# A change to a kernel

A Trainium2 kernel in Tile for eight cores. Each change is traced through the code before it is run; then its result is given, and at the end why.

## The inputs

From the reference program:

~~~python
D_MODEL = 1024
BATCH = 1
SEQ = 2048
DEPTH = 1
HEAD_DIM = 64
A_HEADS = D_MODEL // 128
B_HEADS = D_MODEL // 256
C_HEADS = D_MODEL // 256
A_DIM = A_HEADS * HEAD_DIM
B_DIM = B_HEADS * HEAD_DIM
C_DIM = C_HEADS * HEAD_DIM
D_MIX = A_DIM + B_DIM + C_DIM
IN_SPLITS = (A_DIM, A_DIM, A_DIM, A_HEADS, 2 * B_DIM, B_DIM, B_HEADS, B_HEADS, B_DIM, C_DIM, C_DIM, C_DIM, C_DIM)
IN_WIDTH = 3 * A_DIM + A_HEADS + 4 * B_DIM + 2 * B_HEADS + 4 * C_DIM
Q_BLOCK = 128
MLSTM_CHUNK = 64
HGRN_CHUNK = 16
MLSTM_CONV = 4
FFN_CONV = 3
D_FF = ((8 * D_MODEL // 3 + 255) // 256) * 256
EPS = 1e-6
kernel_name = "hymba_fox_mlstm_hgrn2_trunk"
_drawn_inputs = setup_float32
def setup_float32(seed: int = 0) -> dict:
    key = jax.random.key(0)
    ks = jax.random.split(key, 16)
    f32 = jnp.float32
    nrm = lambda k, shape, s: jax.random.normal(k, shape, f32) * s
    gate_offsets = jnp.concatenate([
        jnp.zeros((3 * A_DIM,), f32), jnp.linspace(1.0, 4.0, A_HEADS, dtype=f32),
        jnp.zeros((3 * B_DIM + B_HEADS,), f32), jnp.linspace(3.0, 6.0, B_HEADS, dtype=f32),
        jnp.zeros((B_DIM + 4 * C_DIM,), f32)])
    return {
        "x": nrm(ks[0], (BATCH, SEQ, D_MODEL), 1.0),
        "lb_logits": nrm(ks[1], (DEPTH, C_DIM), 0.5),
        "norm_mix_g": 1.0 + nrm(ks[2], (DEPTH, D_MODEL), 0.02),
        "w_in": nrm(ks[3], (DEPTH, D_MODEL, IN_WIDTH), D_MODEL ** -0.5),
        "b_in": nrm(ks[4], (DEPTH, IN_WIDTH), 0.02) + gate_offsets,
        "a_q_g": 1.0 + nrm(ks[5], (DEPTH, HEAD_DIM), 0.02),
        "a_k_g": 1.0 + nrm(ks[6], (DEPTH, HEAD_DIM), 0.02),
        "b_conv_w": nrm(ks[7], (DEPTH, MLSTM_CONV, 2 * B_DIM), MLSTM_CONV ** -0.5),
        "out_g": 1.0 + nrm(ks[8], (DEPTH, D_MIX), 0.02),
        "w_out": nrm(ks[9], (DEPTH, D_MIX, D_MODEL), D_MIX ** -0.5),
        "norm_ffn_g": 1.0 + nrm(ks[10], (DEPTH, D_MODEL), 0.02),
        "w_up": nrm(ks[11], (DEPTH, D_MODEL, 2 * D_FF), D_MODEL ** -0.5),
        "ffn_conv_w": nrm(ks[12], (DEPTH, FFN_CONV, 2 * D_FF), FFN_CONV ** -0.5),
        "ffn_conv_b": nrm(ks[13], (DEPTH, 2 * D_FF), 0.02),
        "w_down": nrm(ks[14], (DEPTH, D_FF, D_MODEL), D_FF ** -0.5),
    }
def setup_float32(seed=0):
    import zlib
    import numpy as np
    out = dict(_drawn_inputs(seed))
    spreads = {}
    factors = {'a_q_g': 5.271, 'a_k_g': 5.204, 'out_g': 4.353, 'norm_ffn_g': 4.767, 'ffn_conv_b': 4.729}
    for name, (base, spread) in spreads.items():
        noise = np.random.default_rng([zlib.crc32(name.encode()), seed]).standard_normal(out[name].shape)
        drawn = base * np.exp(spread * noise) if base else spread * noise
        out[name] = __import__('jax').numpy.asarray(drawn.astype(out[name].dtype))
    for name, factor in factors.items():
        out[name] = (out[name] * factor).astype(out[name].dtype)
    return out
def setup_inputs():
    return {k: jnp.asarray(v).astype(jnp.bfloat16) for k, v in setup_float32(0).items()}
~~~

## The kernel

This version passes the check below. Parts that the changes do not touch are left out, as marked.

~~~python
import concourse.bass as bass
import concourse.tile as tile
from concourse import mybir
from concourse.kernels.custom_comms.mesh import (
    tile_mesh_allgather_device,
    tile_mesh_alltoall_device,
)
BF = mybir.dt.bfloat16
HF = mybir.dt.float16
F32 = mybir.dt.float32
ALU = mybir.AluOpType
ACTF = mybir.ActivationFunctionType
AX = mybir.AxisListType
# ... lines 14 to 19 left out
def kernel(tc, ins, outs):
    nc = tc.nc
    V, S, G, T, SY = nc.vector, nc.scalar, nc.gpsimd, nc.tensor, nc.sync
# ... lines 23 to 26 left out
    with (
        tc.tile_pool(name="wbig", bufs=1) as wp,
        tc.tile_pool(name="cst", bufs=1) as cp,
        tc.tile_pool(name="per", bufs=1) as ap,
        tc.tile_pool(name="psB", bufs=2, space=bass.MemoryType.PSUM) as pB,
        tc.tile_pool(name="psC", bufs=1, space=bass.MemoryType.PSUM) as pC,
    ):
        pA_cm = tc.tile_pool(name="psA", bufs=2, space=bass.MemoryType.PSUM)
        pA = pA_cm.__enter__()
        rot_cm = tc.tile_pool(name="rot", bufs=2)
        rp = rot_cm.__enter__()
        att_cm = tc.tile_pool(name="att", bufs=1, side="right")
        tp = att_cm.__enter__()
# ... lines 40 to 46 left out
        def psB(dt=F32):
            n = 512 if dt == F32 else 1024
            t = pB.tile([128, n], dt, name="psb", tag="psb")
            return t
        def psC(tag):
            return pC.tile([128, 512], F32, name="psc" + tag, tag="psc" + tag)
        def act(out_, in_, f, **k):
            return S.activation(out_, in_, f, **k)
        def stt(out_, in0, sc, in1, op0, op1):
            return V.scalar_tensor_tensor(out=out_, in0=in0, scalar=sc, in1=in1, op0=op0, op1=op1)
        def ts(out_, in0, s1, s2, op0, op1=ALU.bypass, eng=None):
            return (eng or V).tensor_scalar(out=out_, in0=in0, scalar1=s1, scalar2=s2, op0=op0, op1=op1)
        def tt(out_, a, b, op, eng=None):
            return (eng or V).tensor_tensor(out=out_, in0=a, in1=b, op=op)
        def mm(o, l, r, start, stop):
            return T.matmul(o, l, r, start=start, stop=stop, skip_group_check=True)
# ... lines 63 to 73 left out
        S.dma_start(out=rowsA[0:8, :].rearrange("h (u d) -> h u d", u=2),
                    in_=b_in[0, 0:1024].rearrange("(u h d) -> h u d", u=2, h=8))
        S.dma_start(out=rowsA[8:16, :], in_=rowsof(ins["norm_mix_g"], 0, 1024))
        wA = wp.tile([128, 28800], BF, name="wA", tag="wA")
# ... lines 78 to 117 left out
        ident = cp.tile([128, 128], BF, name="ident")
        G.memset(ident[:], 0.0)
        G.affine_select(out=ident[:], in_=ident[:], compare_op=ALU.not_equal, fill=1.0, base=0,
                        pattern=[[-1, 128]], channel_multiplier=1)
        identf = cp.tile([128, 128], F32, name="identf")
        G.memset(identf[:], 0.0)
        G.affine_select(out=identf[:], in_=identf[:], compare_op=ALU.not_equal, fill=1.0, base=0,
                        pattern=[[-1, 128]], channel_multiplier=1)
# ... lines 126 to 133 left out
        epst = cp.tile([128, 1], F32, name="epst")
# ... lines 135 to 137 left out
        G.affine_select(out=mQK[:], in_=mQK[:], compare_op=ALU.is_ge, fill=NEG, base=0,
                        pattern=[[-1, 128]], channel_multiplier=1)
        mKQ = cp.tile([128, 128], BF, name="mKQ")
        G.memset(mKQ[:], 0.0)
        G.affine_select(out=mKQ[:], in_=mKQ[:], compare_op=ALU.is_ge, fill=NEG, base=0,
                        pattern=[[1, 128]], channel_multiplier=-1)
        triu = cp.tile([128, 128], F32, name="triu")
        G.affine_select(out=triu[:], in_=onesf[:], compare_op=ALU.is_ge, fill=0.0, base=0,
                        pattern=[[1, 128]], channel_multiplier=-1)
        tbl = cp.tile([128, 8, 8], F32, name="tbl")
        G.affine_select(out=tbl[:], in_=onesf[:, 0:64].rearrange("p (a b) -> p a b", a=8),
                        compare_op=ALU.is_gt, fill=0.0, base=0,
                        pattern=[[1, 8], [-1, 8]], channel_multiplier=0)
        mrow = cp.tile([128, 8], F32, name="mrow")
# ... lines 152 to 179 left out
        def tnorm(src, n, gcol, dst, pool, hook=None):
# ... lines 181 to 184 left out
            ps = psC("b")
# ... lines 186 to 213 left out
        for hp in range(4):
            ps = psA()
# ... lines 216 to 226 left out
            for j in range(2):
                h = hp * 2 + j
                stt(sndh[:, h, 0:256], ps[:, j * 512:j * 512 + 256], cv[:, h:h + 1], rs[:, j * 256:(j + 1) * 256],
                    ALU.add, ALU.mult)
        def logsig(o_, xin, shape, nm):
            a = rp.tile(shape, F32, name=nm + "a")
            m = rp.tile(shape, F32, name=nm + "m")
            act(a[:], xin, ACTF.Abs)
            act(a[:], a[:], ACTF.Exp, scale=-1.0)
            act(a[:], a[:], ACTF.Ln, bias=1.0)
            ts(m[:], xin, 0.0, None, ALU.min)
            tt(o_, m[:], a[:], ALU.subtract)
        zf = tp.tile([128, 2, 8], F32, name="zf")
        for rt in range(2):
            psv = psA()
            ps, pf = psv[:, 0:512], psv[:, 512:1024]
            for k in range(8):
                mm(ps, hT[:, k, 3 + rt * 128:131 + rt * 128], wg[1][:, k, 0:512], k == 0, k == 7)
            for k in range(8):
                mm(pf[:, 0:8], hT[:, k, 3 + rt * 128:131 + rt * 128], wg[1][:, k, 512:520], k == 0, k == 7)
            tt(snd[:, :, 256 + rt * 64:320 + rt * 64], ps.rearrange("p (h d) -> p h d", h=8),
               biasN[:, 0:512].rearrange("p (h d) -> p h d", h=8), ALU.add)
            tt(zf[:, rt, :], pf[:, 0:8], biasN[:, 512:520], ALU.add)
        lfa = tp.tile([128, 2, 8], F32, name="lfa")
        logsig(lfa.rearrange("p a b -> p (a b)"), zf[:].rearrange("p a b -> p (a b)"), [128, 16], "lga")
        V.tensor_copy(snd32[:, :, 192:194], lfa.rearrange("p t h -> p h t"))
        rcv32 = tp.tile([128, 8, 194], F32, name="rcv")
        rcv = rcv32[:].bitcast(BF)
        rcvh = rcv32[:].bitcast(HF)
        tile_mesh_alltoall_device(tc, rcv32[:], snd32[:], "R P S F -> S P R F", replica_groups=GROUPS)
        p0_cm.__exit__(None, None, None)
        bc_cm = tc.tile_pool(name="bc", bufs=1, reuse_waits="tile")
        bp = bc_cm.__enter__()
# ... lines 260 to 264 left out
        for li, m in enumerate(LV):
            cb = bp.tile([128, 128], BF, name=f"cb{m}", tag="cb", bufs=2)
            pat = [[-m, 128 // m], [0, m]] if m > 1 else [[-1, 128]]
            patn = [[m, 128 // m], [0, m]] if m > 1 else [[1, 128]]
            i_ = G.affine_select(out=cb[:], in_=ones[:], compare_op=ALU.is_ge, fill=0.0, base=0,
                            pattern=pat, channel_multiplier=1)
            tc.keep_in_program_order(i_)
            G.affine_select(out=cb[:], in_=cb[:], compare_op=ALU.is_ge, fill=0.0, base=m - 1,
                            pattern=patn, channel_multiplier=-1)
            tt(lmask[:, li, :], cbp[:], cb[:], ALU.subtract, eng=G)
            G.affine_select(out=lmask[:, li, :], in_=lmask[:, li, :], compare_op=ALU.is_gt, fill=0.0, base=0,
# ... lines 276 to 278 left out
        pQ_cm = tc.tile_pool(name="psQ", bufs=2, space=bass.MemoryType.PSUM, reuse_waits="tile")
        pQ = pQ_cm.__enter__()
        def psQ(tag):
            return pQ.tile([128, 512], F32, name="psq" + tag, tag="psq" + tag)
        gw = cp.tile([128, 8, 36], BF, name="gw")
        G.memset(gw[:], 0.0)
        G.tensor_copy(gw[:, :, 0:4], wg[2][:, :, 768:772])
        G.tensor_copy(gw[:, :, 32:36], wg[2][:, :, 772:776])
        zb = bp.tile([128, 4, 259], HF, name="zb")
        for j in range(4):
            ps = psB()
            for k in range(8):
                mm(ps[:, 0:259], wg[2][:, k, j * 128:(j + 1) * 128], hT[:, k, 0:259], k == 0, k == 7)
            act(zb[:, j, :], ps[:, 0:259], ACTF.Identity, bias=cv[:, 8 + j:9 + j])
        ts(zb[:, :, 0:3], zb[:, :, 0:3], flag, None, ALU.mult)
        pg = psB()
# ... lines 295 to 298 left out
        ts(giT[:], pg[0:4, 0:256], cv[0:4, 49:50], None, ALU.add)
        ts(gfT[:], pg[32:36, 0:256], cv[32:36, 49:50], None, ALU.add)
        dgw = bp.tile([128, 4, 4, 128], BF, name="dgw", tag="t4")
        for j in (2, 3, 0, 1):
            for tap in range(4):
                ts(dgw[:, j, tap, :], ident[:], cv[:, 32 + tap * 4 + j:33 + tap * 4 + j], None, ALU.mult, eng=G)
        qa = [tp.tile([128, 512], HF, name=f"qa{t}") for t in range(4)]
        ka = [tp.tile([128, 512], HF, name=f"ka{t}") for t in range(4)]
        va = tp.tile([128, 16, 65], BF, name="va")
        G.memset(va[:, :, 64:65], 1.0)
        V.tensor_copy(va[:, :, 0:64].rearrange("p (r t) d -> p r t d", t=2),
                      rcv[:, :, 256:384].rearrange("p r (t d) -> p r t d", t=2))
        lf = tp.tile([128, 16], F32, name="lf")
        ts(lf[:].rearrange("p (r t) -> p r t", t=2), rcv32[:, :, 192:194], 1.0 / 16, None, ALU.mult)
        pc_ = psQ("2")
        mm(pc_[:, 0:16], triu[:], lf[:], True, True)
        mm(pc_[:, 16:32], onesf[:], lf[:], True, True)
        tot = tp.tile([128, 17], F32, name="tot")
        V.memset(tot[:, 0:1], 0.0)
        totc = tp.tile([128, 16], F32, name="totc")
        V.tensor_copy(totc[:], pc_[:, 16:32])
        V.tensor_tensor_scan(out=tot[:, 1:17], data0=onesf[:, 0:16], data1=totc[:], initial=0.0,
                             op0=ALU.mult, op1=ALU.add)
        negc = tp.tile([128, 16], F32, name="negc")
        stt(negc[:], pc_[:, 0:16], -1.0, tot[:, 0:16], ALU.mult, ALU.subtract)
        csp = tp.tile([128, 16, 3], HF, name="csp")
        for i in range(3):
            V.tensor_copy(csp[:, :, i], negc[:])
            if i < 2:
                tt(negc[:], negc[:], csp[:, :, i], ALU.subtract)
        for t in range(4):
            V.memset(qa[t][64:128, :], 0.0)
            V.memset(ka[t][64:128, :], 0.0)
            V.memset(qa[t][96:99, :], 16.0)
            V.memset(ka[t][64:66, :], 16.0)
            r0, c0 = 4 * (t % 2), 128 * (t // 2)
            ts(qa[t][0:64, :].rearrange("p (r c) -> p r c", r=4), rcvh[0:64, r0:r0 + 4, c0:c0 + 128],
               cv[0:64, 48:49], 0.125, ALU.mult, ALU.mult)
            ts(ka[t][0:64, :].rearrange("p (r c) -> p r c", r=2), rcvh[64:128, 2 * t:2 * t + 2, 0:256],
               cv[64:128, 48:49], None, ALU.mult)
            pr = psQ("1")
            for b in range(4):
                mm(pr[96:99, b * 128:(b + 1) * 128], csp[:, t * 4 + b, :], ident[:], True, True)
            S.copy(ka[t][96:99, :], pr[96:99, 0:512])
        tc.no_sync_barrier()
        nmx = tp.tile([128, 16, 4], F32, name="nmx")
        V.memset(nmx[:], -NEG)
        mhl = tp.tile([128, 16, 2], HF, name="mhl")
        nm = tp.tile([128, 16], F32, name="nm")
        ys = [tp.tile([64, 8, 128], BF, name=f"ys{p}") for p in range(2)]
# ... lines 349 to 353 left out
        def rowmax(t):
            for b in range(4):
                L = (block(t, b) + 1) * 128
                for c in range(0, L, 512):
                    w = min(512, L - c)
                    diag = c + w == L
                    ps = psQ("1")
                    mm(ps[:, 0:w], qa[t][:, b * 128:(b + 1) * 128], ka[c // 512][:, 0:w], True, not diag)
                    if diag:
                        mm(ps[:, w - 128:w], ident[:], mQK[:], False, True)
                    V.tensor_reduce(out=nmx[:, t * 4 + b, c // 512:c // 512 + 1], in_=ps[:, 0:w], axis=AX.X,
                                    op=ALU.max, negate=True)
                    yield
            ib = slice(t * 4, t * 4 + 4)
            V.tensor_reduce(out=nm[:, ib], in_=nmx[:, ib, :], axis=AX.X, op=ALU.min)
            ts(nm[:, ib], nm[:, ib], 1.0 / 16, None, ALU.mult)
            V.tensor_copy(mhl[:, ib, 0], nm[:, ib])
            tt(mhl[:, ib, 1], nm[:, ib], mhl[:, ib, 0], ALU.subtract)
# ... lines 372 to 390 stand in the diff
            so = tp.tile([65, 512], BF, name="so")
            act(so[:], po[0:65, :], ACTF.Square, scale=sc65[:])
            pss = psQ("2")
            mm(pss[0:64, :], ones[0:65, 0:64], so[:], True, True)
            ry = tp.tile([64, 512], F32, name="ry")
            act(ry[:], pss[0:64, :], ACTF.Ln)
            act(ry[:], ry[:], ACTF.Exp, scale=-0.5)
            r0 = 4 * (t % 2)
            stt(ys[t // 2][:, r0:r0 + 4, :], po[0:64, :].rearrange("p (r c) -> p r c", r=4), cv[0:64, 50:51],
                ry[:].rearrange("p (r c) -> p r c", r=4), ALU.mult, ALU.mult)
        def merge(*gens):
            gens = list(gens)
            while gens:
                for g_ in list(gens):
                    if next(g_, "end") == "end":
                        gens.remove(g_)
        yTa = [ap.tile([128, 4, 128], BF, name=f"yTa{p}") for p in range(2)]
        def send_y(p):
            with tc.collective(replica_groups=GROUPS, shared_outs=[yTa[p][:]], sems=1, stream=f"y{p}") as cc:
                (recv,) = cc.sems
                inc = cc.remote_dma_broadcast_einops(yTa[p][:], ys[p][:], remote_sem=recv,
                                                     rearrange="R (c p) S f -> S (R p) c f", sizes={"c": 4, "p": 16})
                cc.wait_inc(recv, inc, acquire=[yTa[p][:]])
        merge(rowmax(0))
        v1 = bp.tile([128, 2, 4, 65], BF, name="v1")
        G.memset(v1[:, :, :, 64:65], 1.0)
        vC = bp.tile([128, 2, 256], BF, name="vC")
        zo = bp.tile([128, 2, 512], BF, name="zo")
        for rt in range(2):
            hs = slice(3 + rt * 128, 131 + rt * 128)
            ps = psB()
            for k in range(8):
                mm(ps[:, 0:256], hT[:, k, hs], wg[2][:, k, 512:768], k == 0, k == 7)
            for k in range(8):
                mm(ps[:, 256:512], hT[:, k, hs], wg[2][:, k, 776:1032], k == 0, k == 7)
            tt(v1[:, rt, :, 0:64], ps[:, 0:256].rearrange("p (h d) -> p h d", h=4),
               biasN[:, 520:776].rearrange("p (h d) -> p h d", h=4), ALU.add)
            tt(zo[:, rt, 0:256], ps[:, 256:512], biasN[:, 776:1032], ALU.add)
            ps2 = psB()
            for k in range(8):
                mm(ps2[:], hT[:, k, hs], wg[3][:, k, 512:1024], k == 0, k == 7)
            tt(vC[:, rt, :], ps2[:, 0:256], biasN[:, 1032:1288], ALU.add)
            tt(zo[:, rt, 256:512], ps2[:, 256:512], biasN[:, 1288:1544], ALU.add)
        xf = bp.tile([128, 1040], F32, name="xf", tag="prX")
# ... lines 435 to 438 left out
        for j in range(2):
            ps = psB()
            for k in range(8):
                mm(ps[:, 0:256], wg[3][:, k, j * 128:(j + 1) * 128], hT[:, k, 3:259], k == 0, k == 7)
            act(xq[:, j, :], ps[:, 0:256], ACTF.Identity, bias=cv[:, 12 + j:13 + j])
            ps = psB()
            for k in range(8):
                mm(ps[:, 0:256], wg[3][:, k, 256 + j * 128:384 + j * 128], hT[:, k, 3:259], k == 0, k == 7)
            b_ = cv[:, 14 + j:15 + j]
            act(fa[:, j, :], ps[:, 0:256], ACTF.Abs, bias=b_)
            ts(fmn[:, j, :], ps[:, 0:256], b_, 0.0, ALU.add, ALU.min)
            ts(fmx[:, j, :], ps[:, 0:256], b_, 0.0, ALU.add, ALU.max)
        wu1 = wp.tile([128, NU1, 2, 8, 256], BF, name="wu1", tag="wA")
        wusrc = ins["w_up"][0].rearrange("(k p) (u j c) -> p u k j c", p=128, u=2, c=256)
        def load_up(dst, d0, j0, j1):
            for j in range(j0, j1):
                for u in range(2):
                    SY.dma_start(out=dst[:, d0 + j - j0, u], in_=wusrc[:, u, :, j, :])
        load_up(wu1, 0, 0, NU1)
        def silu(o_, xin, n, nm):
            e = rp.tile([128, n], F32, name=nm + "e", tag="f2k" if n <= 512 else "f4k", bufs=4 if n <= 512 else 1)
            act(e[:], xin, ACTF.Exp, scale=-1.0)
            act(e[:], e[:], ACTF.Ln, bias=1.0)
            act(e[:], e[:], ACTF.Exp, scale=-1.0)
# ... lines 463 to 466 left out
        sgv = sg[:].rearrange("p (t c) -> p t c", t=2)
        tt(sgv[:, :, 256:512], sgv[:, :, 256:512], zo[:, :, 256:512], ALU.mult, eng=G)
        for rt in range(2):
            tt(sgv[:, rt, :], sgv[:, rt, :], outgN[:], ALU.mult, eng=G)
        qkB = bp.tile([128, 4, 256], BF, name="qkB")
        def conv_qk(p):
            pcv_ = psB()
            for q in range(2):
                j = 2 * p + q
                for tap in range(4):
                    mm(pcv_[:, q * 256:q * 256 + 256], dgw[:, j, tap, :], zb[:, j, tap:tap + 256], tap == 0, tap == 3)
            silu(qkB[:, 2 * p:2 * p + 2, :].rearrange("p a b -> p (a b)"), pcv_[:], 512, "qk")
        conv_qk(1)
# ... lines 480 to 484 left out
        V.tensor_tensor_scan(out=FT[:], data0=onesf[0:4, 0:1].to_broadcast([4, 256]), data1=lfB[:], initial=0.0,
                             op0=ALU.mult, op1=ALU.add)
        tt(gT[0:4, :], giT[:], FT[:], ALU.subtract)
        GT = bp.tile([4, 256], F32, name="GT")
        V.tensor_tensor_scan(out=GT[:], data0=gT[0:4, :], data1=gT[0:4, :], initial=NEG,
# ... lines 490 to 492 left out
        gN = bp.tile([128, 2, 68], F32, name="gN")
        pq = psB()
        for rt in range(2):
            T.transpose(pq[:, rt * 128:rt * 128 + 128], gT[:, rt * 128:(rt + 1) * 128], identf[:])
        V.tensor_copy(gN[:], pq[:, 0:256].rearrange("p (t c) -> p t c", t=2)[:, :, 0:68])
        DG = bp.tile([4, 8], F32, name="DG")
        ts(DG[:, 0:4], identf[0:4, 0:4], GT[:, 255:256], None, ALU.mult)
        ts(DG[:, 4:8], identf[0:4, 0:4], FT[:, 255:256], None, ALU.mult)
        pbc = psB()
# ... lines 502 to 509 left out
        pk = psB(BF)
        for rt in range(2):
            for ti in range(2):
                T.transpose(pk[:, rt * 256 + ti * 128:rt * 256 + ti * 128 + 128],
                            qkB[:, 2 + ti, rt * 128:(rt + 1) * 128], ident[:])
        S.copy(kNB[:], pk[:, 0:512].rearrange("p (t c) -> p t c", t=2))
        wS = bp.tile([128, 2, 4], F32, name="wS")
        tt(wS[:], gN[:, :, 0:4], scl[:, 0:4].unsqueeze(1).to_broadcast([128, 2, 4]), ALU.subtract)
        act(wS[:], wS[:], ACTF.Exp)
        vw = bp.tile([128, 2, 4, 65], BF, name="vw")
        for rt in range(2):
            stt(vw[:, rt], v1[:, rt], 0.125, wS[:, rt, :].unsqueeze(2).to_broadcast([128, 4, 65]), ALU.mult, ALU.mult)
        pU = psB()
        for h in range(4):
            qs = slice(64 * (h % 2), 64 * (h % 2) + 64)
            ti = h // 2
            for rt in range(2):
                mm(pU[qs, ti * 65:ti * 65 + 65], kNB[:, rt, h * 64:(h + 1) * 64], vw[:, rt, h, :], rt == 0, rt == 1)
        V.tensor_copy(pay[:, 0:130], pU[:, 0:130])
        act(fa, fa, ACTF.Exp, scale=-1.0)
        act(fa, fa, ACTF.Ln, bias=1.0)
        tt(fmn[:], fmn[:], fa, ALU.subtract)
        tt(fmx[:], fmx[:], fa, ALU.add)
        kC = bp.tile([128, 2, 256], BF, name="kC")
        act(kC[:], fmx[:], ACTF.Exp, scale=-1.0)
# ... lines 535 to 537 left out
        for j in range(2):
            V.tensor_tensor_scan(out=Bc[:, j, :], data0=onesf[:, 0:1].to_broadcast([128, 256]), data1=fmn[:, j, :],
                                 initial=0.0, op0=ALU.mult, op1=ALU.add)
        V.tensor_copy(pay32[:, 137:139], Bc[:, :, 255:256].rearrange("p a b -> p (a b)"))
        EK = rp.tile([128, 512], BF, name="El", tag="b1k", bufs=4)
        for j in range(2):
            act(EK[:, j * 256:(j + 1) * 256], Bc[:, j, :], ACTF.Exp, scale=-1.0, bias=Bc[:, j, 255:256])
# ... lines 545 to 547 left out
        pk2 = psB(BF)
        for rt in range(2):
            for ti in range(2):
                T.transpose(pk2[:, rt * 256 + ti * 128:rt * 256 + ti * 128 + 128],
                            kd[:, ti, rt * 128:(rt + 1) * 128], ident[:])
        S.copy(kNC[:], pk2[:, 0:512].rearrange("p (t c) -> p t c", t=2))
        pS = psB()
        for h in range(4):
            qs = slice(64 * (h % 2), 64 * (h % 2) + 64)
            ti = h // 2
            for rt in range(2):
                mm(pS[qs, ti * 64:ti * 64 + 64], kNC[:, rt, h * 64:(h + 1) * 64], vC[:, rt, h * 64:(h + 1) * 64],
                   rt == 0, rt == 1)
        V.tensor_copy(pay[:, 130:258], pS[:, 0:128])
        AGr32 = tp.tile([128, 8, 140], F32, name="AGr", tag="snd")
        AGr = AGr32[:].bitcast(BF)
        tile_mesh_allgather_device(tc, AGr32[:], pay32[:], "R P F -> S P R F", replica_groups=GROUPS,
                                   stream="st")
        rst = bp.tile([128, 4, 8], F32, name="rst")
        shf = bp.tile([128, 4, 8], F32, name="shf")
        V.memset(rst[:], 1.0)
        V.memset(rst[:, :, 0:1], 0.0)
        V.memset(shf[:], 0.0)
        yTb = ap.tile([128, 4, 256], BF, name="yTb")
        def side():
            pcn = psC("b")
            for li in range(9):
                m = 256 >> (li + 1) if li < 8 else 0
                R = rp.tile([128, 2, 256], BF, name="Rl", tag="b1k", bufs=4)
                if li < 8:
                    npr = 512 // (2 * m)
                    Bv = Bc[:].rearrange("p a b -> p (a b)").rearrange("p (n u m) -> p n u m", u=2, m=m)
                    Dl = rp.tile([128, 512], F32, name="Dl", tag="f2k", bufs=4)
                    Dv2 = Dl[:].rearrange("p (n w) -> p n w", w=2 * m)
                    Dv = Dl[:].rearrange("p (n u m) -> p n u m", u=2, m=m)
                    tt(Dv2, Bc[:].rearrange("p a b -> p (a b)").rearrange("p (n w) -> p n w", w=2 * m),
                       Bv[:, :, 0, m - 1:m].to_broadcast([128, npr, 2 * m]), ALU.subtract, eng=G)
                    E = rp.tile([128, 512], BF, name="El", tag="b1k", bufs=4)
                    Ev = E[:].rearrange("p (n u m) -> p n u m", u=2, m=m)
                    act(Ev[:, :, 0, :], Dv[:, :, 0, :], ACTF.Exp, scale=-1.0)
                    act(Ev[:, :, 1, :], Dv[:, :, 1, :], ACTF.Exp)
# ... lines 589 to 593 left out
                yield
                rts = [1] if li == 0 else [0, 1]
                pv_ = [psB(), psB()]
                Ac = rp.tile([128, 2, 512], BF, name="Ac", tag="Ac", bufs=2)
                for u in range(2):
                    qs = slice(64 * u, 64 * u + 64)
                    for rt in rts:
                        rs_ = slice(rt * 128, rt * 128 + 128)
                        ls_ = slice(0, 128) if li == 0 else rs_
# ... lines 603 to 606 left out
                yield
                for u in range(2):
                    msk = None if li == 0 else lmask[:, li - 1:li, :].to_broadcast([128, 4, 128])
                    av = Ac[:, u, :].rearrange("p (g t) -> p g t", g=4)
                    if li == 0:
                        S.copy(Ac[:, u, 256:512], pv_[u][:, 256:512])
                    elif u == 0:
                        tt(av, pv_[u].rearrange("p (g t) -> p g t", g=4), msk, ALU.mult)
                    else:
                        Au = rp.tile([128, 512], BF, name="Au", bufs=2)
                        S.copy(Au[:], pv_[u][:])
                        tt(av, Au[:].rearrange("p (g t) -> p g t", g=4), msk, ALU.mult)
                yield
                for rt in rts:
                    lt = 0 if li == 0 else rt
                    for h in range(4):
                        ao = rt * 256 + (h // 2) * 128
                        mm(pcn[:, rt * 256 + h * 64:rt * 256 + 64 + h * 64], Ac[:, h % 2, ao:ao + 128],
                           vC[:, lt, h * 64:(h + 1) * 64], li == 0 and h == 0, False)
            EB = rp.tile([128, 512], BF, name="El", tag="b1k", bufs=4)
# ... lines 627 to 632 stand in the diff
            ts(sp[:], GT[:], -1.0, None, ALU.mult)
            for base in (0, 32, 64):
                V.tensor_copy(Ng[base:base + 4, :], sp[:])
                if base < 64:
                    tt(sp[:], sp[:], Ng[base:base + 4, :], ALU.subtract)
            sel = bp.tile([96, 4, 128], BF, name="sel")
            selc = bp.tile([96, 4], F32, name="selc")
            tt(selc[:], identf[0:96, 0:4], identf[0:96, 32:36], ALU.add)
            tt(selc[:], selc[:], identf[0:96, 64:68], ALU.add)
            V.tensor_copy(sel[:], selc[:].unsqueeze(2).to_broadcast([96, 4, 128]))
            conv_qk(0)
            numB = bp.tile([128, 2, 4, 65], F32, name="numB")
            Am = []
            for h in range(4):
                qs = slice(64 * (h % 2), 64 * (h % 2) + 64)
                ti = h // 2
                pl = psB()
                for st, co, t0, n in ((0, 0, 0, 256), (1, 256, 128, 128)):
                    o_ = pl[:, co:co + n]
                    mm(o_, sel[:, h, :], Ng[:, t0:t0 + n], st == 0, False)
                    mm(pl[:, co:co + 128], ident[:], mKQ[:], False, True)
                D = rp.tile([128, 384], BF, name="D", tag="b1k", bufs=4)
                act(D[:, 0:256], pl[:, 0:256], ACTF.Exp, bias=gN[:, 0, h:h + 1])
                act(D[:, 256:384], pl[:, 256:384], ACTF.Exp, bias=gN[:, 1, h:h + 1])
                yield
                psx = psB()
                for st, co, t0, n in ((0, 0, 0, 256), (1, 256, 128, 128)):
                    mm(psx[:, co:co + n], qkB[qs, 2 + ti, st * 128:(st + 1) * 128], qkB[qs, ti, t0:t0 + n], True, True)
                A = rp.tile([128, 384], BF, name="Am", tag="Am", bufs=4)
                Am.append(A)
                stt(A[:], psx[:, 0:384], 0.125, D[:], ALU.mult, ALU.mult)
                yield
            for rt in range(2):
                pnum = psB()
                for h in range(4):
                    o_ = pnum[:, h * 65:h * 65 + 65]
                    if rt == 0:
                        mm(o_, Am[h][:, 0:128], v1[:, 0, h, :], True, True)
                    else:
                        mm(o_, Am[h][:, 128:256], v1[:, 0, h, :], True, False)
                        mm(o_, Am[h][:, 256:384], v1[:, 1, h, :], False, True)
# ... lines 674 to 772 stand in the diff
                for h in range(4):
                    mm(pi[:, h * 65:h * 65 + 65], qkB[:, h // 2, rs_], Cpz[:, h, :], True, True)
                n1 = rp.tile([128, 4, 65], F32, name="n1", tag="f2k", bufs=4)
                n2 = rp.tile([128, 4, 65], F32, name="n2", tag="f2k", bufs=4)
                tt(n1[:], numB[:, rt], a1[:, rt, :].unsqueeze(2).to_broadcast([128, 4, 65]), ALU.mult)
                tt(n2[:], pi[:, 0:260].rearrange("p (h d) -> p h d", h=4),
                   a2[:, rt, :].unsqueeze(2).to_broadcast([128, 4, 65]), ALU.mult)
                tt(n1[:], n1[:], n2[:], ALU.add)
                yield
                dn = rp.tile([128, 4], F32, name="dn")
                act(dn[:], n1[:, :, 64], ACTF.Abs)
                tt(dn[:], dn[:], thr[:, rt, :], ALU.max)
                V.reciprocal(dn[:], dn[:])
                tt(obc[:, rt, 0:256].rearrange("p (h d) -> p h d", h=4), n1[:, :, 0:64],
                   dn[:].unsqueeze(2).to_broadcast([128, 4, 64]), ALU.mult)
# ... lines 788 to 806 stand in the diff
                for g_ in list(gens):
                    if next(g_, "end") == "end":
                        gens.remove(g_)
                yield
        def chain(*gens):
            for g_ in gens:
                yield from g_
        def attention():
            yield from zipped(rowmax(1), probs(0))
            yield from zipped(chain(rowmax(2), rowmax(3)), probs(1))
            send_y(0)
# ... lines 818 to 824 stand in the diff
        fp = fp_cm.__enter__()
        wu2 = fp.tile([128, 11 - NU1, 2, 8, 256], BF, name="wu2")
        load_up(wu2, 0, NU1, 11)
        x1 = fp.tile([128, 8, 256], BF, name="x1")
        h2 = ap.tile([128, 8, 256], HF, name="h2", tag="hT")
        def out_proj(p, tiles):
            cs = slice(p * 128, p * 128 + 128)
            for ki in range(8):
                kk = ki if p == 0 else (ki + 4) % 8
                for c in range(8):
                    r_ = yTa[p][:, kk, :] if kk < 4 else yTb[:, kk - 4, cs]
                    mm(tiles[c // 4][:, (c % 4) * 128:(c % 4) * 128 + 128], wo[:, kk, c * 128:(c + 1) * 128], r_,
                       ki == 0 and c % 4 == 0, ki == 7)
            for c4 in range(2):
                tt(x1[:, c4 * 4:c4 * 4 + 4, cs], tiles[c4].rearrange("p (c n) -> p c n", c=4),
                   xT[:, c4 * 4:c4 * 4 + 4, 3 + p * 128:131 + p * 128], ALU.add)
            tnorm(x1[:, :, cs], 128, 24, h2[:, :, cs], fp)
# ... lines 842 to 844 left out
        def up_mm(j, pj, cs):
            for u in range(2):
                for k in range(8):
                    js = slice((j % 2) * 128, (j % 2) * 128 + 128)
                    wt = wu1[:, j // 2, u, k, js] if j // 2 < NU1 else wu2[:, j // 2 - NU1, u, k, js]
                    mm(pj[:, u, :], wt, h2[:, k, cs], k == 0, k == 7)
        def conv(j, pj, n, a):
            for u in range(2):
                jj = j + 22 * u
                pu = pj[:, u, :]
                act(a[:, u, 0:n], pu, ACTF.Identity, scale=cw[:, 2, jj:jj + 1], bias=cw[:, 3, jj:jj + 1])
                stt(a[:, u, 1:n], pu[:, 0:n - 1], cw[:, 1, jj:jj + 1], a[:, u, 1:n], ALU.mult, ALU.add)
                stt(a[:, u, 2:n], pu[:, 0:n - 2], cw[:, 0, jj:jj + 1], a[:, u, 2:n], ALU.mult, ALU.add)
        def glu(j, a, c0, n):
            sl = fp.tile([128, 256], BF, name="slg", bufs=2)
            act(sl[:, 2:n], a[:, 0, 2:n], ACTF.Silu)
            tt(ga[:, j, c0 + 2:c0 + n], sl[:, 2:n], a[:, 1, 2:n], ALU.mult, eng=G)
        pv2 = psC("b")[:].bitcast(BF)
        T.transpose(pv2[:, 0:88], rows2[:], ident[0:88, 0:88])
        T.transpose(pv2[:, 128:216], rows3[:], ident[0:88, 0:88])
        V.tensor_copy(cw[:, 0:2, :].rearrange("p a b -> p (a b)"), pv2[:, 0:88])
        V.tensor_copy(cw[:, 2:4, :].rearrange("p a b -> p (a b)"), pv2[:, 128:216])
        out_proj(0, [psB(), psB()])
        att_cm.__exit__(None, None, None)
        fq_cm = tc.tile_pool(name="ffn2", bufs=1, side="right", reuse_waits="tile")
# ... lines 870 to 874 left out
        out_proj(1, [psQ("2"), psQ("2")])
        tc.keep_in_program_order(S.preload_act_table_set("silu_and_others"))
        pQ_cm.__exit__(None, None, None)
        pF_cm = tc.tile_pool(name="psF", bufs=4, space=bass.MemoryType.PSUM, reuse_waits="tile")
        pF = pF_cm.__enter__()
        for j in range(22):
            ps = pF.tile([128, 512], F32, name="psu", tag="psu")
            pj = ps.rearrange("p (u c) -> p u c", u=2)
            a = fp.tile([128, 2, 256], F32, name="cva", bufs=3)
            up_mm(j, pj, slice(0, 256))
            S.copy(uh[:, j], pj[:, :, 254:256])
            conv(j, pj, 256, a)
            G.tensor_copy(pcv[:, j], a[:, :, 0:2])
            glu(j, a, 0, 256)
        def patch(prev, nj):
            pt_ = fp.tile([128, 2, 22], F32, name="pt_")
            w1v = cw[:, 1, :].rearrange("p (u j) -> p u j", u=2)[:, :, 0:nj]
            w0v = cw[:, 0, :].rearrange("p (u j) -> p u j", u=2)[:, :, 0:nj]
            for col, pc_i, wv in ((0, 1, w1v), (0, 0, w0v), (1, 1, w0v)):
                tt(pt_[:, :, 0:nj], prev(pc_i), wv, ALU.mult)
                pv_ = pcv[:, 0:nj, :, col].rearrange("p j u -> p u j")
                tt(pv_, pv_, pt_[:, :, 0:nj], ALU.add)
            slp = fp.tile([128, 22, 2], F32, name="slp")
            act(slp[:, 0:nj], pcv[:, 0:nj, 0, :], ACTF.Silu)
            tt(ga[:, 0:nj, 0:2], slp[:, 0:nj], pcv[:, 0:nj, 1, :], ALU.mult)
        uhr = fp.tile([128, 8, 88], F32, name="uhr", tag="sq")
        tile_mesh_allgather_device(tc, uhr[:], uh[:].rearrange("p j u c -> p (j u c)"), "R P F -> S P R F",
                                   replica_groups=GROUPS, stream="ha")
        up_ = fp.tile([128, 2, 2, 22], F32, name="up_")
        ts(up_[:].rearrange("p c u j -> p j u c"),
# ... lines 905 to 910 left out
        for pi_, (rt, c0, w) in enumerate(((1, 0, 512), (1, 512, 512), (0, 0, 512), (0, 512, 256), (0, 768, 256))):
            ps = psB()
            for j in range(22):
                mm(ps[:, 0:w], ga[:, j, rt * 128:(rt + 1) * 128], wd[:, j, c0:c0 + w], j == 0, False)
            for k in range(w // 128):
                mm(ps[:, k * 128:(k + 1) * 128], x1[:, c0 // 128 + k, rt * 128:128 + rt * 128], ident[:], False, True)
            fo_ = fo[:, rt * 2 + c0 // 512, c0 % 512:c0 % 512 + w]
            S.copy(fo_, ps[:, 0:w])
            fa_ = fall[:, rt * 2 + c0 // 512, :, c0 % 512:c0 % 512 + w]
            tile_mesh_allgather_device(tc, fa_, fo_, "R P F -> S P R F", replica_groups=GROUPS,
# ... lines 921 to 925 left out
~~~

## The check

Each version is built for the chip and then run in the instruction-level simulator with its race detector on. The run must end, and the outputs must be finite and agree with the reference within bounds. A version can fail by a data race, a semaphore race, a deadlock, NaN or inf, wrong values, a read of memory that it has not written, or a refusal by the build. The simulator fills memory that was never written with NaN and refuses most reads of bytes that still belong to an earlier tile. Tile gives a tile its slot at its first write; tiles of one tag take their slots in the order in which the code first writes them, while other ready work may be reordered; a deadlock over slots is found when the kernel is built.

## Change 1, to the kernel above

~~~diff
--- before.py
+++ after.py
@@ -372,19 +372,28 @@
             pr = psQ("1")
             for b in range(4):
                 mm(pr[64:66, b * 128:(b + 1) * 128], mhl[:, t * 4 + b, :], ident[:], True, True)
-            V.tensor_copy(qa[t][64:66, :], pr[64:66, :])
+            if t:
+                S.copy(qa[t][64:66, :], pr[64:66, :])
+            else:
+                V.tensor_copy(qa[t][64:66, :], pr[64:66, :])
         def probs(t):
             po = psC("a")
             nj = block(t, 3) + 1
-            for j in range(nj):
+            def qk(j):
                 b0 = min(b for b in range(4) if block(t, b) >= j)
                 off = b0 * 128
                 dg = block(t, b0) == j
-                ps = psQ("2")
-                P = tp.tile([128, 512], BF, name="P", bufs=4)
+                ps = psQ("2" if t < 2 or j % 2 else "1")
                 mm(ps[:, off:512], ka[j // 4][:, (j % 4) * 128:(j % 4) * 128 + 128], qa[t][:, off:512], True, not dg)
                 if dg:
                     mm(ps[:, off:off + 128], ident[:], mKQ[:], False, True)
+                return ps, off
+            nxt = qk(0)
+            for j in range(nj):
+                ps, off = nxt
+                if j + 1 < nj:
+                    nxt = qk(j + 1)
+                P = tp.tile([128, 512], BF, name="P", bufs=4)
                 act(P[:, off:512], ps[:, off:512], ACTF.Exp)
                 mm(po[0:65, off:512], va[:, j, :], P[:, off:512], j == 0, j == nj - 1)
                 yield
@@ -627,6 +636,115 @@
             act(EB[:], Bc[:].rearrange("p a b -> p (a b)"), ACTF.Exp)
             qt = bp.tile([128, 2, 256], BF, name="qt")
             tt(qt[:].rearrange("p a b -> p (a b)"), EB[:], qC[:].rearrange("p a b -> p (a b)"), ALU.mult)
+            sc8 = bp.tile([128, 8, 8], F32, name="sc8")
+            V.tensor_copy(sc8[:], AGr32[:, :, 129:137])
+            V.tensor_copy(shf[:, :, 1:8], AGr32[:, 0:7, 133:137].rearrange("p r h -> p h r"))
+            Ax = bp.tile([128, 4, 8], F32, name="Ax")
+            V.tensor_tensor_scan(out=Ax[:].rearrange("p h r -> p (h r)"), data0=rst[:].rearrange("p h r -> p (h r)"),
+                                 data1=shf[:].rearrange("p h r -> p (h r)"), initial=0.0, op0=ALU.mult, op1=ALU.add)
+            Pm = bp.tile([128, 8, 4], F32, name="Pm")
+            tt(Pm[:], sc8[:, :, 0:4], Ax[:].rearrange("p h r -> p r h"), ALU.subtract)
+            mneg = bp.tile([128, 8], F32, name="mneg")
+            ts(mneg[:], mrow[:], 1.0, 1e30, ALU.subtract, ALU.mult)
+            mb = mrow[:].unsqueeze(2).to_broadcast([128, 8, 4])
+            tt(Pm[:], Pm[:], mb, ALU.mult)
+            tt(Pm[:], Pm[:], mneg[:].unsqueeze(2).to_broadcast([128, 8, 4]), ALU.add)
+            Gp = bp.tile([128, 4], F32, name="Gp")
+            V.tensor_reduce(out=Gp[:], in_=Pm[:].rearrange("p r h -> p h r"), axis=AX.X, op=ALU.max)
+            wB = bp.tile([128, 8, 4], F32, name="wB")
+            tt(wB[:], Pm[:], Gp[:].unsqueeze(1).to_broadcast([128, 8, 4]), ALU.subtract)
+            act(wB[:], wB[:], ACTF.Exp)
+            tt(wB[:], wB[:], mb, ALU.mult)
+            Aow = bp.tile([128, 4], F32, name="Aow")
+            tmp4 = bp.tile([128, 8, 4], F32, name="tmp4")
+            tt(tmp4[:], sc8[:, :, 4:8], mb, ALU.mult)
+            V.tensor_reduce(out=Aow[:], in_=tmp4[:].rearrange("p r h -> p h r"), axis=AX.X, op=ALU.add)
+            tt(Gp[:], Gp[:], Aow[:], ALU.add)
+            yield
+            wsl = bp.tile([128, 8, 2], F32, name="wsl")
+            wBv = wB[:].rearrange("p r (t u) -> p r t u", u=2)
+            V.tensor_copy(wsl[0:64], wBv[0:64, :, :, 0])
+            V.tensor_copy(wsl[64:128], wBv[64:128, :, :, 1])
+            prB = bp.tile([128, 8, 130], F32, name="prB", tag="prX")
+            for ti in range(2):
+                tt(prB[:, :, ti * 65:ti * 65 + 65], AGr[:, :, ti * 65:ti * 65 + 65],
+                   wsl[:, :, ti:ti + 1].to_broadcast([128, 8, 65]), ALU.mult, eng=G)
+            CpF = bp.tile([128, 130], F32, name="CpF")
+            V.tensor_reduce(out=CpF[:], in_=prB[:].rearrange("p r c -> p c r"), axis=AX.X, op=ALU.add)
+            def pad_copy(dst, src, w):
+                V.memset(dst[:], 0.0)
+                for u in range(2):
+                    us = slice(64 * u, 64 * u + 64)
+                    V.tensor_copy(dst[us].rearrange("p (t u) d -> p t u d", u=2)[:, :, u, :],
+                                  src[us, :].rearrange("p (t d) -> p t d", d=w))
+            Cpz = bp.tile([128, 4, 65], BF, name="Cpz")
+            pad_copy(Cpz, CpF[:], 65)
+            yield
+            bt = bp.tile([128, 2, 8], F32, name="bt")
+            tt(bt[:], AGr32[:, :, 137:139].rearrange("p r t -> p t r"), mrow[:].unsqueeze(1).to_broadcast([128, 2, 8]),
+               ALU.mult)
+            bi = bp.tile([128, 2, 8], F32, name="bi")
+            V.tensor_tensor_scan(out=bi[:].rearrange("p t r -> p (t r)"),
+                                 data0=rst[:, 0:2, :].rearrange("p h r -> p (h r)"),
+                                 data1=bt[:].rearrange("p t r -> p (t r)"), initial=0.0, op0=ALU.mult, op1=ALU.add)
+            sx = bp.tile([128, 2, 8], F32, name="sx")
+            tt(sx[:], bi[:, :, 7:8].to_broadcast([128, 2, 8]), bi[:], ALU.subtract)
+            act(sx[:], sx[:], ACTF.Exp)
+            tt(sx[:], sx[:], mrow[:].unsqueeze(1).to_broadcast([128, 2, 8]), ALU.mult)
+            prC = bp.tile([128, 8, 130], F32, name="prC", tag="prX")
+            for ti in range(2):
+                tt(prC[:, :, ti * 64:ti * 64 + 64], AGr[:, :, 130 + ti * 64:194 + ti * 64],
+                   sx[:, ti, :].unsqueeze(2).to_broadcast([128, 8, 64]), ALU.mult, eng=G)
+            SpF = bp.tile([128, 128], F32, name="SpF")
+            V.tensor_reduce(out=SpF[:], in_=prC[:, :, 0:128].rearrange("p r c -> p c r"), axis=AX.X, op=ALU.add)
+            Spz = bp.tile([128, 4, 64], BF, name="Spz")
+            pad_copy(Spz, SpF[:], 64)
+            yield
+            GN, FN = gN[:, :, 32:36], gN[:, :, 64:68]
+            gpb = Gp[:].unsqueeze(1).to_broadcast([128, 2, 4])
+            Gt = bp.tile([128, 2, 4], F32, name="Gt")
+            tt(Gt[:], GN, gpb, ALU.max)
+            a1 = bp.tile([128, 2, 4], F32, name="a1")
+            tt(a1[:], GN, Gt[:], ALU.subtract)
+            act(a1[:], a1[:], ACTF.Exp)
+            a2 = bp.tile([128, 2, 4], F32, name="a2")
+            tt(a2[:], gpb, Gt[:], ALU.subtract)
+            act(a2[:], a2[:], ACTF.Exp)
+            thr = bp.tile([128, 2, 4], F32, name="thr")
+            tt(thr[:], FN, Gt[:], ALU.add)
+            act(thr[:], thr[:], ACTF.Exp, scale=-1.0)
+            yield
+            yBC = bp.tile([128, 2, 512], BF, name="yBC")
+            obc = bp.tile([128, 2, 512], F32, name="obc", tag="t4")
+            rn = bp.tile([128, 2, 8], F32, name="rn")
+            def norm_gate(part, src):
+                ps_ = slice(part * 256, part * 256 + 256)
+                hs_ = slice(part * 4, part * 4 + 4)
+                ssq = rp.tile([128, 2, 256], F32, name="ssq", tag="f2k", bufs=4)
+                act(ssq[:], src, ACTF.Square)
+                V.tensor_reduce(out=rn[:, :, hs_], in_=ssq[:].rearrange("p t (h d) -> p t h d", h=4), axis=AX.X, op=ALU.add)
+                act(rn[:, :, hs_], rn[:, :, hs_], ACTF.Ln, scale=1.0 / 64, bias=epst[:])
+                act(rn[:, :, hs_], rn[:, :, hs_], ACTF.Exp, scale=-0.5)
+                for rt in range(2):
+                    tt(obc[:, rt, ps_].rearrange("p (h d) -> p h d", h=4), src[:, rt].rearrange("p (h d) -> p h d", h=4),
+                       rn[:, rt, hs_].unsqueeze(2).to_broadcast([128, 4, 64]), ALU.mult)
+                    tt(yBC[:, rt, ps_], obc[:, rt, ps_], sgv[:, rt, ps_], ALU.mult)
+            def to_yT(kh):
+                py = psB(BF)
+                for k in range(2):
+                    for rt in range(2):
+                        T.transpose(py[:, k * 256 + rt * 128:k * 256 + rt * 128 + 128],
+                                    yBC[:, rt, kh * 256 + k * 128:kh * 256 + k * 128 + 128], ident[:])
+                S.copy(yTb[:, 2 * kh:2 * kh + 2, :], py[:, 0:512].rearrange("p (k c) -> p k c", k=2))
+            yield
+            for rt in range(2):
+                for h in range(4):
+                    mm(pcn[:, rt * 256 + h * 64:rt * 256 + 64 + h * 64], qt[:, h // 2, rt * 128:rt * 128 + 128], Spz[:, h, :],
+                       False, True)
+            norm_gate(1, pcn.rearrange("p (t c) -> p t c", t=2))
+            yield
+            to_yT(1)
+            yield
             Ng = bp.tile([96, 256], BF, name="Ng")
             sp = rp.tile([4, 256], F32, name="sp", tag="f2k", bufs=4)
             V.memset(Ng[:], 0.0)
@@ -674,99 +792,7 @@
                 S.copy(numB[:, rt], pnum[:, 0:260].rearrange("p (h d) -> p h d", h=4))
                 yield
             yield
-            sc8 = bp.tile([128, 8, 8], F32, name="sc8")
-            V.tensor_copy(sc8[:], AGr32[:, :, 129:137])
-            V.tensor_copy(shf[:, :, 1:8], AGr32[:, 0:7, 133:137].rearrange("p r h -> p h r"))
-            Ax = bp.tile([128, 4, 8], F32, name="Ax")
-            V.tensor_tensor_scan(out=Ax[:].rearrange("p h r -> p (h r)"), data0=rst[:].rearrange("p h r -> p (h r)"),
-                                 data1=shf[:].rearrange("p h r -> p (h r)"), initial=0.0, op0=ALU.mult, op1=ALU.add)
-            Pm = bp.tile([128, 8, 4], F32, name="Pm")
-            tt(Pm[:], sc8[:, :, 0:4], Ax[:].rearrange("p h r -> p r h"), ALU.subtract)
-            mneg = bp.tile([128, 8], F32, name="mneg")
-            ts(mneg[:], mrow[:], 1.0, 1e30, ALU.subtract, ALU.mult)
-            mb = mrow[:].unsqueeze(2).to_broadcast([128, 8, 4])
-            tt(Pm[:], Pm[:], mb, ALU.mult)
-            tt(Pm[:], Pm[:], mneg[:].unsqueeze(2).to_broadcast([128, 8, 4]), ALU.add)
-            Gp = bp.tile([128, 4], F32, name="Gp")
-            V.tensor_reduce(out=Gp[:], in_=Pm[:].rearrange("p r h -> p h r"), axis=AX.X, op=ALU.max)
-            wB = bp.tile([128, 8, 4], F32, name="wB")
-            tt(wB[:], Pm[:], Gp[:].unsqueeze(1).to_broadcast([128, 8, 4]), ALU.subtract)
-            act(wB[:], wB[:], ACTF.Exp)
-            tt(wB[:], wB[:], mb, ALU.mult)
-            Aow = bp.tile([128, 4], F32, name="Aow")
-            tmp4 = bp.tile([128, 8, 4], F32, name="tmp4")
-            tt(tmp4[:], sc8[:, :, 4:8], mb, ALU.mult)
-            V.tensor_reduce(out=Aow[:], in_=tmp4[:].rearrange("p r h -> p h r"), axis=AX.X, op=ALU.add)
-            tt(Gp[:], Gp[:], Aow[:], ALU.add)
-            yield
-            wsl = bp.tile([128, 8, 2], F32, name="wsl")
-            wBv = wB[:].rearrange("p r (t u) -> p r t u", u=2)
-            V.tensor_copy(wsl[0:64], wBv[0:64, :, :, 0])
-            V.tensor_copy(wsl[64:128], wBv[64:128, :, :, 1])
-            prB = bp.tile([128, 8, 130], F32, name="prB", tag="prX")
-            for ti in range(2):
-                tt(prB[:, :, ti * 65:ti * 65 + 65], AGr[:, :, ti * 65:ti * 65 + 65],
-                   wsl[:, :, ti:ti + 1].to_broadcast([128, 8, 65]), ALU.mult)
-            CpF = bp.tile([128, 130], F32, name="CpF")
-            V.tensor_reduce(out=CpF[:], in_=prB[:].rearrange("p r c -> p c r"), axis=AX.X, op=ALU.add)
-            def pad_copy(dst, src, w):
-                V.memset(dst[:], 0.0)
-                for u in range(2):
-                    us = slice(64 * u, 64 * u + 64)
-                    V.tensor_copy(dst[us].rearrange("p (t u) d -> p t u d", u=2)[:, :, u, :],
-                                  src[us, :].rearrange("p (t d) -> p t d", d=w))
-            Cpz = bp.tile([128, 4, 65], BF, name="Cpz")
-            pad_copy(Cpz, CpF[:], 65)
-            yield
-            bt = bp.tile([128, 2, 8], F32, name="bt")
-            tt(bt[:], AGr32[:, :, 137:139].rearrange("p r t -> p t r"), mrow[:].unsqueeze(1).to_broadcast([128, 2, 8]),
-               ALU.mult)
-            bi = bp.tile([128, 2, 8], F32, name="bi")
-            V.tensor_tensor_scan(out=bi[:].rearrange("p t r -> p (t r)"),
-                                 data0=rst[:, 0:2, :].rearrange("p h r -> p (h r)"),
-                                 data1=bt[:].rearrange("p t r -> p (t r)"), initial=0.0, op0=ALU.mult, op1=ALU.add)
-            sx = bp.tile([128, 2, 8], F32, name="sx")
-            tt(sx[:], bi[:, :, 7:8].to_broadcast([128, 2, 8]), bi[:], ALU.subtract)
-            act(sx[:], sx[:], ACTF.Exp)
-            tt(sx[:], sx[:], mrow[:].unsqueeze(1).to_broadcast([128, 2, 8]), ALU.mult)
-            prC = bp.tile([128, 8, 130], F32, name="prC", tag="prX")
-            for ti in range(2):
-                tt(prC[:, :, ti * 64:ti * 64 + 64], AGr[:, :, 130 + ti * 64:194 + ti * 64],
-                   sx[:, ti, :].unsqueeze(2).to_broadcast([128, 8, 64]), ALU.mult)
-            SpF = bp.tile([128, 128], F32, name="SpF")
-            V.tensor_reduce(out=SpF[:], in_=prC[:, :, 0:128].rearrange("p r c -> p c r"), axis=AX.X, op=ALU.add)
-            Spz = bp.tile([128, 4, 64], BF, name="Spz")
-            pad_copy(Spz, SpF[:], 64)
-            yield
-            GN, FN = gN[:, :, 32:36], gN[:, :, 64:68]
-            gpb = Gp[:].unsqueeze(1).to_broadcast([128, 2, 4])
-            Gt = bp.tile([128, 2, 4], F32, name="Gt")
-            tt(Gt[:], GN, gpb, ALU.max)
-            a1 = bp.tile([128, 2, 4], F32, name="a1")
-            tt(a1[:], GN, Gt[:], ALU.subtract)
-            act(a1[:], a1[:], ACTF.Exp)
-            a2 = bp.tile([128, 2, 4], F32, name="a2")
-            tt(a2[:], gpb, Gt[:], ALU.subtract)
-            act(a2[:], a2[:], ACTF.Exp)
-            thr = bp.tile([128, 2, 4], F32, name="thr")
-            tt(thr[:], FN, Gt[:], ALU.add)
-            act(thr[:], thr[:], ACTF.Exp, scale=-1.0)
-            yield
-            yBC = bp.tile([128, 2, 512], BF, name="yBC")
-            obc = bp.tile([128, 2, 512], F32, name="obc", tag="t4")
-            rn = bp.tile([128, 2, 8], F32, name="rn")
-            def norm_gate(part, src):
-                ps_ = slice(part * 256, part * 256 + 256)
-                hs_ = slice(part * 4, part * 4 + 4)
-                ssq = rp.tile([128, 2, 256], F32, name="ssq", tag="f2k", bufs=4)
-                act(ssq[:], src, ACTF.Square)
-                V.tensor_reduce(out=rn[:, :, hs_], in_=ssq[:].rearrange("p t (h d) -> p t h d", h=4), axis=AX.X, op=ALU.add)
-                act(rn[:, :, hs_], rn[:, :, hs_], ACTF.Ln, scale=1.0 / 64, bias=epst[:])
-                act(rn[:, :, hs_], rn[:, :, hs_], ACTF.Exp, scale=-0.5)
-                for rt in range(2):
-                    tt(obc[:, rt, ps_].rearrange("p (h d) -> p h d", h=4), src[:, rt].rearrange("p (h d) -> p h d", h=4),
-                       rn[:, rt, hs_].unsqueeze(2).to_broadcast([128, 4, 64]), ALU.mult)
-                    tt(yBC[:, rt, ps_], obc[:, rt, ps_], sgv[:, rt, ps_], ALU.mult)
+            yield
             for rt in range(2):
                 rs_ = slice(rt * 128, rt * 128 + 128)
                 pi = psB()
@@ -788,19 +814,8 @@
             yield
             norm_gate(0, obc[:, :, 0:256])
             yield
-            for rt in range(2):
-                for h in range(4):
-                    mm(pcn[:, rt * 256 + h * 64:rt * 256 + 64 + h * 64], qt[:, h // 2, rt * 128:rt * 128 + 128], Spz[:, h, :],
-                       False, True)
-            norm_gate(1, pcn.rearrange("p (t c) -> p t c", t=2))
-            for kh in range(2):
-                yield
-                py = psB(BF)
-                for k in range(2):
-                    for rt in range(2):
-                        T.transpose(py[:, k * 256 + rt * 128:k * 256 + rt * 128 + 128],
-                                    yBC[:, rt, kh * 256 + k * 128:kh * 256 + k * 128 + 128], ident[:])
-                S.copy(yTb[:, 2 * kh:2 * kh + 2, :], py[:, 0:512].rearrange("p (k c) -> p k c", k=2))
+            yield
+            to_yT(0)
         def zipped(*gens):
             gens = list(gens)
             while gens:
@@ -818,7 +833,14 @@
             yield from probs(2)
             yield from probs(3)
             send_y(1)
-        merge(attention(), side())
+        def weave(main, other, n):
+            live = True
+            while live:
+                for _ in range(n):
+                    live = live and next(main, "end") != "end"
+                next(other, None)
+            merge(other)
+        weave(attention(), side(), 1)
         bc_cm.__exit__(None, None, None)
         rot_cm.__exit__(None, None, None)
         fp_cm = tc.tile_pool(name="ffn", bufs=1, reuse_waits="tile")
~~~

### Trace

1. The diff, hunk by hunk.
   - `rowmax` tail: for t ≥ 1 the copy of `pr[64:66, :]` into `qa[t][64:66, :]` moves from `V` to `S`. It touches psQ tag "1" and `qa`.
   - `probs`: the score matmul moves into `qk(j)`, issued one trip ahead. The tag is "2" for t < 2, and alternates "1" (even j) and "2" (odd j) for t ≥ 2. `P` is made later in the trip.
   - `side`, first block: `sc8` through `thr`, `norm_gate`, a new `to_yT`, the `qt`·`Spz` matmuls into `pcn`, `norm_gate(1, ...)` and `to_yT(1)` move ahead of `Ng`, `sel` and `conv_qk(0)`. The `prB` and `prC` products move to `G`. It touches bp tags "prX" and "t4", rp tag "f2k", and psB tag "psb".
   - `side`, later: the old block goes, and the tail keeps `norm_gate(0, ...)` and `to_yT(0)`.
   - `merge(attention(), side())` becomes `weave(attention(), side(), 1)`.

2. The `S.copy`. Its source is F32 PSUM at partitions 64 to 65, and its destination is HF SBUF at the same partitions. ScalarE may read PSUM and write SBUF. `pr` is written by the four `mm` lines just before, over all 512 columns. Rows 96:99 already take an `S.copy` from PSUM. Its neighbours on ScalarE are the Exp calls of `probs(t-1)`, which do not read `qa[t]`. This line is sound.

3. The pipelined `probs`, with tag "2" at bufs=2. For t = 0, `qk(0)` takes slot 0. In trip 0, `qk(1)` takes slot 1, then `act` reads slot 0. In trip 1, `qk(2)` needs slot 0, whose only reader is the Exp of trip 0, already in the code. A middle trip j writes tile j+1 after Exp j-1. The last trip makes no new tile, since `j + 1 < nj` is false. `pss = psQ("2")` then waits on an Exp already issued. At most two tiles are live, so this closes.

4. Tag "1" for t ≥ 2. Can it cross `rowmax`? In `attention`, `probs(2)` starts only after `zipped(chain(rowmax(2), rowmax(3)), probs(1))` has ended. Every earlier "1" tile then has its reduce or copy written. Even and odd j use two slots per tag, and no later instruction is needed to free one. `P` has four slots and is written by `act` on `off:512`, exactly what the `po` matmul reads. The order of writes into `po` stays j = 0 to nj-1. This closes.

5. New `G` operands. `prB` and `prC` are SBUF F32, `AGr` is an SBUF view, and `wsl` and `sx` are SBUF broadcasts. No operand is in PSUM, which the Trainium skill's GPSIMD page forbids to that engine. `prB[:, :, 0:130]` is fully written by two 65-wide halves. Only `prC[:, :, 0:128]` is read, covered by two 64-wide halves. On tag "prX", `prB` is read by the `CpF` reduce before `prC` is first written. These close.

6. Moved names. `gN`, `GT`, `FT`, `mrow`, `rst` and `shf` are made before `side` is entered. `pcn` gets its nine `li` trips first, then the `qt`·`Spz` matmuls with start False, as in the old order. `sgv` and `epst` are older still. For part 1, `norm_gate` reads `pcn` and writes `rn[:, :, 4:8]`, `obc[:, :, 256:512]` and `yBC[:, :, 256:512]`. `to_yT(1)` reads `yBC[:, rt, 512*1/2 + k*128 ...]`, that is columns 256 to 511, so it reads only written columns. No unwritten read appears here.

7. Tag "t4" in `bp`, which is `tc.tile_pool(name="bc", bufs=1, ...)`. Its two printed tiles are
   `dgw = bp.tile([128, 4, 4, 128], BF, name="dgw", tag="t4")` and
   `obc = bp.tile([128, 2, 512], F32, name="obc", tag="t4")`. Both are 4096 bytes per partition, neither overrides `bufs`, and they share one slot. `obc` gets it at its first write, after every access to `dgw` has finished. Who reads `dgw` last? `conv_qk(p)` reads `dgw[:, j, tap, :]` with j = 2p+q. `conv_qk(1)` runs before `side` and reads j = 2, 3. `conv_qk(0)` runs inside `side` and reads j = 0, 1.
   - Before the change: `conv_qk(0)` precedes `numB`, and the first write of `obc` comes after that, so the slot is free in time.
   - After the change: `norm_gate(1, ...)` makes the first write to `obc`, through `tt(obc[:, rt, ps_]..., ALU.mult)`. `conv_qk(0)` comes later, after `V.tensor_copy(sel[:], ...)`.
   So `obc` now waits for eight matmuls written after it.

8. Could reordering satisfy that wait? `conv_qk(0)` needs `dgw`, `zb` and a psB tile, none of them derived from `obc`. Taken alone, its matmuls could be pulled ahead of the VectorE write. The psB tile settles it. In written order the "psb" first writes are:
   - the last `li` trip's `pv_` pair,
   - `py = psB(BF)` in `to_yT(1)`,
   - `pcv_ = psB()` in `conv_qk(0)`.
   All three come from `psB`, whose tag is "psb". Tiles of one tag are first written in code order, so `pcv_` cannot be first written before `py`. A spare second slot does not help, because the restriction is on order.

9. Closing the chain.
   - `py` is first written by `T.transpose(py[...], yBC[:, rt, 256 + k*128 ...], ident[:])`, which needs `yBC[:, rt, 256:512]`.
   - `yBC[:, rt, ps_]` is written by `tt(yBC[:, rt, ps_], obc[:, rt, ps_], sgv[:, rt, ps_], ALU.mult)`, which needs `obc`.
   - `obc` needs the "t4" slot, hence the end of `dgw`.
   - `dgw` ends with the matmuls of `conv_qk(0)`, whose output is `pcv_`.
   - `pcv_` must follow `py`.
   This is a cycle: py → yBC → obc → dgw's last read → pcv_ → py. Every link is a data dependency, a slot or the tag order, so no schedule avoids it. It is a wait over slots that the build detects. Could `obc` overwrite `dgw` early instead, giving wrong values? No: a tile's release depends on all its accessors, the later ones included.

10. Could left-out lines give "t4" a second slot? The `bp` line and both tile lines are printed, with bufs=1 and no override. The verdict rests on them.

11. Remaining tags. `EB`, on "b1k", is read by `qt` at once. `ssq`, on "f2k", is read by its reduce before `sp` is made. Neither waits on later code. `to_yT(0)` and `norm_gate(0, ...)` stay last, where `conv_qk(0)` is already written.

12. `weave`: each round advances `attention` once while live, then `side` once. `merge(other)` drains `side` afterwards, and `next(other, None)` tolerates an early end. No generator is lost. Interleaving cannot alter the cycle, since all of its members lie in `side`, in a fixed order.

13. Weighing. Steps 2 to 6, 11 and 12 leave no race, illegal operand or unwritten read. Steps 7 to 9 give one certain fault: `obc` is first written while `dgw`, in the same single slot, still has readers that sit behind `py` in the "psb" order. The expected result is a deadlock over slots reported when the kernel is built, before any value is computed.

Verdict before the run: it deadlocks (chance of passing: 3 in 100).

### Result

The version deadlocked.

~~~text
concourse.bass_interp.DeadlockException: Deadlock detected!
Tile fall_2793 (needed by I-2824, InstRemoteDMABroadcastHostgenTriggerAnt from custom_comms/mesh.py::135) is waiting for a slot of tag 'wA' of pool 'wbig' (bufs=1); all of that tag's slots are held by wu1_831.
Tile pscb_1927 (needed by I-1928, InstMatmult from kernel.py::885) is waiting for a slot of tag 'pscb' (without tag= or offset=, a tile's tag is its name) of pool 'psC' (bufs=1); all of that tag's slots are held by pscb_987.
Tile obc_1565 (needed by I-1583, InstTensorTensor from kernel.py::60) is waiting for a slot of tag 't4' of pool 'bc' (bufs=1); all of that tag's slots are held by dgw_582.
If the tiles on a line above must be live at the same time, raise bufs= for their tag or give some of them another tag.
Core 0, ins I-1584, InstTensorTensor from kernel.py::60 deadlocked waiting for instruction I-1583, InstTensorTensor from kernel.py::60 to complete in instruction I-1584
Core 0, ins I-1585, InstTensorTensor from kernel.py::60 deadlocked waiting for instruction I-1583, InstTensorTensor from kernel.py::60 to start in instruction I-1585
Core 0, ins I-1591, InstMatmult from kernel.py::736 deadlocked waiting for instruction I-1584, InstTensorTensor from kernel.py::60 to complete in instruction I-1591
Core 0, ins I-1592, InstMatmult from kernel.py::736 deadlocked waiting for instruction I-1586, InstTensorTensor from kernel.py::60 to complete in instruction I-1592
Core 0, ins I-1592, InstMatmult from kernel.py::736 deadlocked waiting for instruction I-1591, InstMatmult from kernel.py::736 to start in instruction I-1592
Core 0, ins I-1593, InstMatmult from kernel.py::736 deadlocked waiting for instruction I-1592, InstMatmult from kernel.py::736 to start in instruction I-1593
Core 0, ins I-1594, InstMatmult from kernel.py::736 deadlocked waiting for in
~~~

## Trying a fix

Steps 7 to 9 of the trace found it: `obc_1565`, needed by I-1583, waits for the one "t4" slot of pool `bc`, held by `dgw_582`. A repair must write `conv_qk(0)`, the last reader of `dgw`, before `norm_gate(1, ...)`; that adds no space.

~~~diff
--- before.py
+++ after.py
@@ -742,4 +742,5 @@
                     mm(pcn[:, rt * 256 + h * 64:rt * 256 + 64 + h * 64], qt[:, h // 2, rt * 128:rt * 128 + 128], Spz[:, h, :],
                        False, True)
+            conv_qk(0)
             norm_gate(1, pcn.rearrange("p (t c) -> p t c", t=2))
             yield
@@ -759,5 +760,4 @@
             tt(selc[:], selc[:], identf[0:96, 64:68], ALU.add)
             V.tensor_copy(sel[:], selc[:].unsqueeze(2).to_broadcast([96, 4, 128]))
-            conv_qk(0)
             numB = bp.tile([128, 2, 4, 65], F32, name="numB")
             Am = []
~~~

`pcv_` now comes before `py` in the "psb" order, and its matmuls need only `dgw` and `zb`, so `dgw` is released before `obc` is written. `qkB[:, 0:2]` is written earlier and still read later by `psx` and `pi`. The "f2k" tile of `silu` is read before `ssq` needs a slot. No tile or byte is added. The waits on `pscb_987` and `wu1_831` look downstream; a fault hidden behind them is the remaining risk. Chance of passing: 88 in 100.

The patched version passed the check.

The check passed, so the patch cures the deadlock for the check; it was not run on a chip. It adds no tile and keeps the rest of the change, but gives up having `norm_gate(1, ...)` and `to_yT(1)` ahead of `conv_qk(0)`. "A repair must write" is too strong: giving `obc` the tag "prX" would also break the circle, since the last tile on that tag, `prC`, has its last reader written before `norm_gate(1, ...)`. "need only `dgw` and `zb`" omits the "psb" slot.

## Why change 1 failed

A tile gets its slot at its first write, once every accessor of the slot's earlier holder has finished, and tiles of one tag are first written in code order. Both rules are Tile's. The original kernel shared "t4" in the same way, and was protected because `conv_qk(0)` was written before the `rt` loop whose `tt(obc[:, rt, 0:256]...` wrote `obc` first. The change made `norm_gate(1, ...)` the first writer of `obc` and put it and `to_yT(1)` ahead of `conv_qk(0)`, so `obc` waits for the reader of `dgw`, whose output tile queues behind `py`, which needs `obc`.

On a chip. The build stops while the instructions are being ordered, so no program exists and nothing reaches a chip.

The trace in hindsight. Steps 7 to 9 decided it. The message confirms the `obc` and `dgw` link; the "psb" link rests on the stated tag order.

Step 2 is false in "Its neighbours on ScalarE are the Exp calls of `probs(t-1)`". The code runs `zipped(chain(rowmax(2), rowmax(3)), probs(1))`, and `probs(2)` starts only after this has ended, so the copy for t = 3 is written before any Exp call of `probs(2)`; activations of `side` are interleaved too. Its finding is unharmed, since `probs(1)` reads `qa[1]`.

The patched version keeps the pipelined `probs`, the `G` products and `weave`, and passed with all of them together; no run tested one of them alone. Step 10 set left-out lines aside; the message agrees.

To carry over. When a block is moved earlier in a Tile kernel, list each tile that takes over the slot of an older tile, and check that the older tile's last reader is still written before the newcomer's first write. If it is not, check whether that reader waits in any way, for example through its data, a slot, the tag order of its own output tile or a fixed order on its engine, for anything that depends on the newcomer.
